# A change to a kernel

A Trainium2 kernel in raw Bass. Each change is traced through the code before it is run; then its result is given, and at the end why.

## The inputs

From the reference program:

~~~python
D_MODEL = 1024
BATCH = 1
SEQ = 1024
DEPTH = 1
D_MIX = D_MODEL
HEAD_DIM = 128
GM_HEADS = 4
GM_WIDTH = GM_HEADS * HEAD_DIM
GM_CHUNK = 128
DN_HEADS = 4
DN_DK = 128
DN_DV = 128
DN_KEY = DN_HEADS * DN_DK
DN_VAL = DN_HEADS * DN_DV
DN_CHUNK = 64
CONV_W = 4
D_IN = 2 * GM_WIDTH + 2 * DN_KEY + 2 * DN_VAL + 2 * DN_HEADS
N_EXPERTS = 32
TOP_K = 4
D_FF = D_MODEL
SWIGLU_LIMIT = 7.0
SWIGLU_ALPHA = 1.702
MOE_BLOCK = 128
EPS = 1e-6
kernel_name = "hymba_gmlp_gdn_moe_layer"
_drawn_inputs = setup_inputs
def setup_inputs(seed: int = 0) -> dict:
    key = jax.random.key(seed)
    ks = jax.random.split(key, 20)
    f32 = jnp.float32
    nrm = lambda k, shape, scale: jax.random.normal(k, shape, f32) * scale
    gain = lambda k, shape: 1.0 + 0.02 * jax.random.normal(k, shape, f32)
    dt = jnp.exp(jax.random.uniform(ks[8], (DEPTH, DN_HEADS), f32, np.log(1e-3), np.log(1e-1)))
    return {
        "x": nrm(ks[0], (BATCH, SEQ, D_MODEL), 1.0),
        "norm_mix_g": gain(ks[1], (DEPTH, D_MODEL)),
        "w_in": nrm(ks[2], (DEPTH, D_MODEL, D_IN), D_MODEL ** -0.5),
        "gm_norm_g": gain(ks[3], (DEPTH, GM_HEADS, HEAD_DIM)),
        "gm_ws": nrm(ks[4], (DEPTH, GM_HEADS, GM_CHUNK, GM_CHUNK), GM_CHUNK ** -0.5),
        "gm_bs": gain(ks[5], (DEPTH, GM_HEADS, GM_CHUNK)),
        "dn_conv_w": nrm(ks[6], (DEPTH, CONV_W, 3 * DN_KEY), CONV_W ** -0.5),
        "dn_a_log": jnp.log(jax.random.uniform(ks[7], (DEPTH, DN_HEADS), f32, 1.0, 16.0)),
        "dn_dt_bias": dt + jnp.log(-jnp.expm1(-dt)),
        "dn_norm_g": gain(ks[9], (DEPTH, DN_DV)),
        "w_out": nrm(ks[10], (DEPTH, D_MIX, D_MODEL), D_MIX ** -0.5),
        "norm_ffn_g": gain(ks[11], (DEPTH, D_MODEL)),
        "router_w": nrm(ks[12], (DEPTH, D_MODEL, N_EXPERTS), D_MODEL ** -0.5),
        "router_b": nrm(ks[13], (DEPTH, N_EXPERTS), 0.01),
        "exp_w_gu": nrm(ks[14], (DEPTH, N_EXPERTS, D_MODEL, 2 * D_FF), D_MODEL ** -0.5),
        "exp_b_gu": nrm(ks[15], (DEPTH, N_EXPERTS, 2 * D_FF), 0.01),
        "exp_w_down": nrm(ks[16], (DEPTH, N_EXPERTS, D_FF, D_MODEL), D_FF ** -0.5),
        "exp_b_down": nrm(ks[17], (DEPTH, N_EXPERTS, D_MODEL), 0.01),
        "final_norm_g": gain(ks[18], (D_MODEL,)),
    }
def setup_inputs(seed=0):
    import zlib
    import numpy as np
    out = dict(_drawn_inputs(seed))
    spreads = {}
    factors = {'gm_norm_g': 2.924, 'exp_b_gu': 8.0, 'exp_b_down': 8.0, 'final_norm_g': 2.9}
    for name, (base, spread) in spreads.items():
        noise = np.random.default_rng([zlib.crc32(name.encode()), seed]).standard_normal(out[name].shape)
        drawn = base * np.exp(spread * noise) if base else spread * noise
        out[name] = __import__('jax').numpy.asarray(drawn.astype(out[name].dtype))
    for name, factor in factors.items():
        out[name] = (out[name] * factor).astype(out[name].dtype)
    return out
~~~

## The kernel

This version passes the check below. Parts that the changes do not touch are left out, as marked.

~~~python
import concourse.bass as bass
from concourse import mybir
from contextlib import ExitStack, contextmanager
D, SEQ, P = 1024, 1024, 128
KT, TT = D // P, SEQ // P
H, W = 4, 512
NE, TOPK, F = 32, 4, 1024
CONV = 4
EPS = 1e-6
LIMIT, ALPHA = 7.0, 1.702
CAP = 256
WIDTHS = (224, 204, 196, 184, 176, 168, 164, 160, 156, 152, 148, 144, 140, 136, 132,
# ... lines 13 to 18 left out
NMORE = SEQ * TOPK // CAP + NE
STRIDE = SEQ + CAP
U0, V0, Q0, Z0, A0 = 0, W, 2 * W, 5 * W, 6 * W
LROWS = NE * STRIDE
HROWS = SEQ + CAP
# ... lines 24 to 38 stand in the diff
    fp32, i32, u32 = mybir.dt.float32, mybir.dt.int32, mybir.dt.uint32
    ALU, ACT, AX = mybir.AluOpType, mybir.ActivationFunctionType, mybir.AxisListType
    ds = bass.ds
    ctx = ExitStack()
    with ctx:
        def sb(name, shape, dt=fp32):
            return ctx.enter_context(nc.sbuf_tensor(name, shape, dt))
        sems = {}
        def S(name, slot=None):
            key = name if slot is None else f"{name}_{slot}"
            if key not in sems:
                sems[key] = nc.alloc_semaphore(name=key)
# ... lines 51 to 62 stand in the diff
        fin_g = sb("fin_g", [P, D])
        gmg = sb("gmg", [P, W])
        dng = sb("dng", [P, P])
        rb = sb("rb", [P, NE])
        alog = sb("alog", [P, H])
        dtb = sb("dtb", [P, H])
        NV = CONV * 12 + KT + H + KT
        vT = sb("vT", [P, NV])
        conv_T, mixg_T, bs_T, ffng_T = vT[:, 0:48], vT[:, 48:56], vT[:, 56:60], vT[:, 60:68]
        bgu_T = sb("bgu_T", [P, NE * 16])
        bd_T = sb("bd_T", [P, NE * KT])
        rw = sb("rw", [P, KT, NE])
        wsT = sb("wsT", [P, H, P])
        small = sb("small", [P, 160])
# ... lines 77 to 90 stand in the diff
            a = used[0] if at is None else at
            if at is None:
                used[0] += cols
            assert a + cols <= AW, (a, cols)
            return arena[:, a:a + cols]
# ... lines 96 to 126 left out
        used[0] = work0
        Pm, nW, EV, QD, LT, AT, Tm, Um, kbg, ke, vb = [[cut(512) for _ in range(2)] for _ in range(11)]
        Sm = cut(512)
        mixT = [r3(cut(1024), KT) for _ in range(2)]
        xh = [cut(1024) for _ in range(2)]
        egl = [small[:, 0:4], small[:, 4:8]]
        oss = [small[:, 8:12], small[:, 12:16]]
        osq = kbg
        oh = [cut(128).rearrange("p (j e) -> p j e", j=TOPK) for _ in range(2)]
# ... lines 136 to 141 stand in the diff
        by_rank, own = cut(NE)[0:NE, :], cut(1)[0:NE, :]
        pick = cut(NMORE * NE).rearrange("p (a b) -> p a b", b=NE)
        part = cut(NMORE * NE).rearrange("p (a b) -> p a b", b=NE)
        tabf = cut(NTAB)
        plan_end = used[0]
        used[0] = 0
        wslot = [r3(cut(4096), KT) for _ in range(6)]
        assert used[0] == 6 * 4096
        used[0] = plan_end
# ... lines 151 to 164 left out
        ps = ctx.enter_context(nc.psum_tensor("ps", [P, 8, 512], fp32))
        def bank(n):
            return ps[:, n, :]
        flat = ps[:].rearrange("p b c -> p (b c)")
# ... lines 169 to 174 stand in the diff
            return ap.unsqueeze(1).broadcast_to([P, n, ap.shape[1]])
        w_in_v = w_in[0].rearrange("(k p) n -> p k n", p=P)
        gu_v = exp_w_gu[0].rearrange("e (k p) (g n) -> e p k g n", p=P, g=2)
        dn_v = exp_w_down[0].rearrange("e (k p) n -> e p k n", p=P)
        def mean_eps(cell, n):
            return nc.vector.tensor_scalar(cell, cell, 1.0 / n, EPS, ALU.mult, ALU.add)
# ... lines 181 to 185 left out
        def _(sp):
            def load_x(t):
                sp.dma_start(xr[:, t, :], x[0, t * P:(t + 1) * P, :]).then_inc(S("x_in", t), 16)
            sp.dma_start(cst[:, 0:C_LV], consts[:, 0:C_LV]).then_inc(S("ident_in"), 16)
# ... lines 190 to 195 left out
            sp.dma_start(cst[:, C_IOTA:NCST], consts[:, C_IOTA:NCST]).then_inc(S("cst_in"), 16)
# ... lines 197 to 199 left out
            sp.dma_start(wuvz[:, :, 512:768], w_in_v[:, :, U0:U0 + 256]).then_inc(S("wu_in"), 16)
# ... lines 201 to 206 left out
            sp.dma_start(wuvz[:, :, 768:1024], w_in_v[:, :, U0 + 256:U0 + W]).then_inc(S("wz_in"), 16)
# ... lines 208 to 213 left out
            sp.dma_start(cst[:, C_LV:C_IOTA], consts[:, C_LV:C_IOTA]).then_inc(S("levels_in"), 16)
# ... lines 215 to 236 left out
            for s in range(2):
                sp.dma_start(LT[s], gb_dram[1, s].rearrange("h p -> (h p)").partition_broadcast(P)).then_inc(S("be_row"), 16)
            sp.wait_ge(S("be_row"), 32)
        @block.gpsimd
        def _(pool):
# ... lines 242 to 247 left out
            def z_gain(t):
                pool.wait_ge(S("z_silu"), t + 1)
                v.tensor_tensor(heads(zs[:, t, :]), heads(zs[:, t, :]), over_heads(dng[:]), ALU.mult).then_inc(S("z_gain"), 1)
            x_root(0)
            pool.wait_ge(S("gmg_in"), 16)
            for t in range(TT):
# ... lines 254 to 258 left out
                v.tensor_tensor(heads(vsq), heads(gv), over_cols(small[:, 16:20]), ALU.mult).then_inc(S("vn_a"), 1)
# ... lines 260 to 267 left out
            def weight_sums(u):
# ... lines 269 to 272 left out
                v.tensor_tensor(sA[0], a21, a22, ALU.add).then_inc(S("sum"), 1)
                pool.wait_ge(S("sum"), 4 * u + 1)
                v.tensor_tensor(sA[1], sA[0], a11, ALU.subtract).then_inc(S("sum"), 1)
                v.tensor_tensor(a21, a11, a21, ALU.subtract).then_inc(S("sum"), 1)
# ... lines 277 to 279 left out
                v.tensor_tensor(sA[2], a12, sA[1], ALU.subtract).then_inc(S("sum"), 1)
# ... lines 281 to 285 left out
            v.tensor_tensor(rw[:], rw[:], over_cols(ffng_T, NE), ALU.mult).then_inc(S("rw_gain"), 1)
# ... lines 287 to 293 left out
        def _(act):
# ... lines 295 to 317 left out
            def decay_exps():
# ... lines 319 to 327 left out
                act.sem_inc(S("ga_exp"), 1)
# ... lines 329 to 338 left out
            def first_decays():
                for s in range(2):
# ... lines 341 to 347 left out
                    a.activation(EV[s], EV[s], ACT.Exp, scale=-1.0).then_inc(S("first_E"), 1)
# ... lines 349 to 361 left out
            for u in range(6):
# ... lines 363 to 365 left out
                a.activation(cb[1][:, CONV - 1:CONV - 1 + 512], bank(7 * u % 6), ACT.Copy).then_inc(S("p1_sb"), 1)
# ... lines 367 to 376 left out
                if 1 <= u <= 4:
                    norm_roots(2 * u - 1)
# ... lines 379 to 385 stand in the diff
                    act.wait_ge(S("sum"), 24)
                silu_half(2 * u + 1, 0)
# ... lines 388 to 391 left out
        def _(pe):
# ... lines 393 to 404 left out
            def x_columns(t):
                if t:
                    pe.wait_ge(S("xn"), t)
                    rows = xn[t % 2]
                else:
                    pe.wait_ge(S("x_in", 0), 16)
                    rows = xr[:, 0, :]
# ... lines 412 to 429 left out
            t_.transpose(ps[:, 3, 0:NV], vec_raw[0:NV, :], ident[0:NV, 0:NV]).then_inc(S("vec_T"), 1)
            for t in range(TT):
                pe.wait_ge(S("xT_free"), 2 * t + 2)
                if t == 1:
                    pe.wait_ge(S("x_rs"), 1)
                    t_.transpose(bank(7)[:, 0:P], small[:, 20:21].broadcast_to([P, P]), ident).then_inc(S("rs_row"), 1)
# ... lines 436 to 480 left out
            for u in range(6):
# ... lines 482 to 497 left out
                if u == 1:
                    pe.wait_ge(S("g_ready"), 1)
                    t_.matmul(bank(6)[:, 0:TT * H], tri, g_all[:].rearrange("p t h -> p (t h)"), start=True, stop=True).then_inc(S("gc_ps"), 1)
# ... lines 501 to 522 left out
        def _(dve):
# ... lines 524 to 528 left out
            for n in ("gv_free", "gu_free", "gt_free", "vn_free", "vec_done"):
                dve.sem_inc(S(n), 1)
            def parameters():
# ... lines 532 to 536 left out
                dve.sem_inc(S("par_done"), 1)
# ... lines 538 to 545 left out
            def x_out(t):
                for hf in range(2):
                    q = 2 * t + hf
                    dve.wait_ge(S("xT"), q + 1)
                    v.tensor_tensor(yT[:, 4 * hf:4 * hf + 4, t * P:(t + 1) * P], heads(bank((0, 1, 7)[q % 3])),
                                    over_cols(mixg_T[:, 4 * hf:4 * hf + 4]), ALU.mult).then_inc(S("xT_free"), 1)
            def column_sums(t):
# ... lines 553 to 559 left out
                v.tensor_tensor(tB[2][:, :, at], tB[1][:, :, at], b21, ALU.subtract).then_inc(S("t_sums"), 1)
            x_out(0)
            x_scale(0)
            for t in range(TT):
                if t + 1 < TT:
# ... lines 565 to 567 left out
                    if t == 1:
                        first = yT[:, :, 0:P]
                        dve.wait_ge(S("rs_row"), 1)
                        v.tensor_tensor(first, first, bank(7)[:, 0:P].unsqueeze(1).broadcast_to([P, KT, P]), ALU.mult).then_inc(S("rs_used"), 1)
# ... lines 572 to 589 left out
                for n in ("gv_free", "gu_free", "gt_free", "vn_free"):
                    dve.sem_inc(S(n), 1)
            dve.wait_ge(S("z_proj"), TT)
            v.tensor_tensor(y_part(0, 1), y_part(1, 1), y_part(0, 1), ALU.subtract).then_inc(S("t_sums"), 1)
# ... lines 594 to 596 left out
            def decays():
# ... lines 598 to 601 left out
                dve.sem_inc(S("ga_y"), 1)
                dve.wait_ge(S("ga_exp"), 1)
                v.tensor_scalar(g_all[:], g_all[:], 0.0, None, ALU.max)
                v.tensor_scalar(be_all[:], be_all[:], 1.0, None, ALU.add)
                v.tensor_scalar(small[:, 24:28], small[:, 24:28], -1.0, None, ALU.mult)
                dve.drain()
                v.tensor_tensor(g_all[:], g_all[:], bx_all[:], ALU.add)
                v.reciprocal(be_all[:], be_all[:])
                dve.drain()
# ... lines 611 to 617 stand in the diff
                dve.drain()
                acc = cacc[s][:, to:to + n]
                v.tensor_scalar(acc, cb[s][:, to:to + n], conv_T[:, c:c + 1], None, ALU.mult)
                for j in range(1, CONV):
                    dve.drain()
                    last = v.scalar_tensor_tensor(acc, cb[s][:, to + j:to + j + n], conv_T[:, 12 * j + c:12 * j + c + 1],
                                                  acc, ALU.mult, ALU.add)
# ... lines 625 to 632 left out
            lo, hi = slice(CONV - 1, CONV - 1 + 512), slice(CONV - 1 + 512, CONV - 1 + 1024)
# ... lines 634 to 684 left out
        def _(sp):
# ... lines 686 to 718 left out
        def _(pool):
            v = nc.gpsimd
            def masked(i, s):
                pool.wait_ge(S("Eb", s), i + 1)
                v.tensor_tensor(heads(EV[s]), heads(EV[s]), over_heads(tri), ALU.mult).then_inc(S("E", s), 1)
            def queries(i, s):
                if i:
                    pool.wait_ge(S("EB", s), i)
                v.tensor_tensor(heads(QD[s]), heads(QD[s]), qkvT[:, 0:4, cols(2 * i + s)], ALU.mult).then_inc(S("QD", s), 1)
            def start(i):
# ... lines 729 to 740 stand in the diff
                    pool.wait_ge(S("o_var", s), i + 1)
                    rsqrt(oss[s]).then_inc(S("o_rs", s), 1)
# ... lines 743 to 747 left out
            def lists(i, s):
                pool.wait_ge(S("dest", s), i + 1)
                t = 2 * i + s
# ... lines 751 to 767 stand in the diff
                else:
                    for s in range(2):
# ... lines 770 to 776 stand in the diff
                if 0 < i < PAIRS - 1:
                    for s in range(2):
# ... lines 779 to 788 left out
        def _(act):
            a = nc.scalar
            def start(i):
                for s in (1, 0):
                    b0 = 4 * s
                    act.wait_ge(S("Bp", s), i)
                    act.wait_ge(S("state"), 2 * i - 1 + s)
                    a.activation(egl[s], heads(bank(b0))[:, :, P - 1], ACT.Exp).then_inc(S("egl", s), 1)
                    a.activation(QD[s], bank(b0), ACT.Exp).then_inc(S("EB", s), 1)
                    act.wait_ge(S("dD", s), i)
                    a.activation(EV[s], EV[s], ACT.Exp).then_inc(S("E_exp", s), 1)
# ... lines 800 to 805 left out
            def hT_copy(i, s, banks=(1, 5)):
                act.wait_ge(S("hT_ps", s), i + 1)
                for half, bk in enumerate(banks):
                    last = a.activation(h_cols(2 * i + s)[:, 4 * half:4 * half + 4, :], heads(bank(bk)), ACT.Copy)
                last.then_inc(S("hT_sb", s), 1)
            def logits(i, s):
                act.wait_ge(S("lg_ps", s), i + 1)
                act.wait_ge(S("h_rs", s), i + 1)
                a.activation(lg[s], bank(4 * s + 1)[:, 0:NE], ACT.Copy, scale=small[:, 28 + s:29 + s]).then_inc(S("lg_sb", s), 1)
            def h_norm(i, s):
                act.wait_ge(S("h_rs", s), i + 1)
                a.activation(mixT[s].rearrange("p a b -> p (a b)"), xh[s], ACT.Copy, scale=small[:, 28 + s:29 + s]
                             ).then_inc(S("h2_ready", s), 1)
            def gate_exp(i, s):
                act.wait_ge(S("rel", s), i + 1)
                a.activation(gx[s][:, 0:TOPK], gx[s][:, 0:TOPK], ACT.Exp, accum_out=gx[s][:, TOPK:TOPK + 1]).then_inc(S("rel_exp", s), 1)
            def finish(i):
# ... lines 823 to 825 left out
                for s in range(2):
                    act.wait_ge(S("vt", s), i + 1)
                    for h in range(H):
                        last = a.activation(vb[s][:, h * P:(h + 1) * P], bank(4 * s + 3)[:, h * P:(h + 1) * P], ACT.Copy,
                                            scale=be_all[:, 2 * i + s, h:h + 1])
                    last.then_inc(S("vb", s), 1)
                for s in range(2):
                    act.wait_ge(S("kt", s), i + 1)
                    for h in range(H):
# ... lines 835 to 851 stand in the diff
                for s in range(2):
                    act.wait_ge(S("vnew", s), i + 1)
                    a.activation(EV[s], bank(4 * s), ACT.Copy).then_inc(S("vn_sb", s), 1)
# ... lines 855 to 866 left out
            for s in range(2):
                if s:
                    act.wait_ge(S("hq_ps"), 1)
                    a.activation(h_cols(2 * PAIRS - 1)[:, 0:4, :], heads(bank(2)), ACT.Copy).then_inc(S("hq_sb"), 1)
# ... lines 871 to 875 left out
                h_norm(PAIRS - 1, s)
        @block.tensor
        def _(pe):
            t_ = nc.tensor
            def four(out_bank, left, right, name, start=True, stop=True):
                for h in range(H):
# ... lines 882 to 893 stand in the diff
                pe.wait_ge(S("vn_sb", s), i)
                pe.wait_ge(S("nwT", s), i)
                for h in range(H):
                    last = t_.transpose(bank(b0)[:, h * P:(h + 1) * P], gc_all[:, c, h:h + 1].broadcast_to([P, P]), ident)
# ... lines 898 to 901 left out
            def h_columns(i, s):
                if s:
                    pe.wait_ge(S("hT_sb", 0), i + 1)
# ... lines 905 to 907 left out
            def logits(i, s):
                pe.wait_ge(S("hT_sb", s), i + 1)
                for k in range(KT):
                    last = t_.matmul(bank(4 * s + 1)[:, 0:NE], h_cols(2 * i + s)[:, k, :], rw[:, k, :], start=(k == 0), stop=(k == KT - 1))
                last.then_inc(S("lg_ps", s), 1)
# ... lines 913 to 916 left out
            def chunk(i):
                def keys(s):
                    b0, c = 4 * s, 2 * i + s
# ... lines 920 to 925 left out
                def queries(s):
                    b0, c = 4 * s, 2 * i + s
# ... lines 928 to 935 left out
                for s in range(2):
                    b0, c = 4 * s, 2 * i + s
# ... lines 938 to 942 left out
                for s in range(2):
                    b0, c = 4 * s, 2 * i + s
# ... lines 945 to 947 left out
                    for h in range(H):
                        last = t_.transpose(bank(b0)[:, h * P:(h + 1) * P], qkvT[:, 4 + h, cols(c)], ident)
                    last.then_inc(S("kt", s), 1)
# ... lines 951 to 981 stand in the diff
                            last.then_inc(S("PU", s), 1)
                    if i and l == 1:
                        for s in range(2):
                            pe.wait_ge(S("AT", s), i + 1)
                        h_columns(i - 1, 0)
# ... lines 987 to 992 stand in the diff
                    pe.wait_ge(S("Ul", s), i + 1)
                    four(bank(4 * s + 3), kbg[s], Um[s], S("wT", s))
                def values(s):
                    for h in range(H):
                        c_ = slice(h * P, (h + 1) * P)
                        t_.matmul(bank(4 * s)[:, c_], Um[s][:, c_], vb[s][:, c_], start=(h == 0), stop=False)
# ... lines 999 to 1094 left out
            pe.wait_ge(S("hT_sb", 0), i + 1)
# ... lines 1096 to 1101 left out
        def _(dve):
            v = nc.vector
            v.memset(count[:], 0.0)
            def start(i):
                for s in (1, 0):
                    b0, c = 4 * s, 2 * i + s
# ... lines 1108 to 1111 left out
                for s in (1, 0):
                    dve.wait_ge(S("Bb", s), i)
                    dve.wait_ge(S("E_exp", s), i)
                    v.tensor_tensor(LT[s], EV[s], bank(4 * s + 3), ALU.mult).then_inc(S("Eb", s), 1)
                dve.drain()
            def h_mean(i, s):
                dve.wait_ge(S("h_ss", s), i + 1)
                mean_eps(small[:, 28 + s:29 + s], D).then_inc(S("h_var", s), 1)
            def chunk(i):
# ... lines 1121 to 1130 stand in the diff
                    v.tensor_tensor(AT[s], EV[s], bank(4 * s + 1), ALU.mult).then_inc(S("AT", s), 1)
# ... lines 1132 to 1144 stand in the diff
                    for s in range(2):
                        b0 = 4 * s
                        if l == 1:
# ... lines 1148 to 1167 stand in the diff
                def states(s):
                    dve.wait_ge(S("kv", s), i + 1)
                    if i:
                        dve.wait_ge(S("egl", s), i)
                    for h in range(H):
                        c_ = slice(h * P, (h + 1) * P)
                        last = v.scalar_tensor_tensor(Sm[:, c_], Sm[:, c_], egl[s][:, h:h + 1], bank(4 * s + 2)[:, c_], ALU.mult, ALU.add)
                    last.then_inc(S("state"), 1)
                def normed(s):
# ... lines 1177 to 1179 left out
                    v.tensor_tensor(heads(vb[s]), heads(bank(4 * s + 1)), over_cols(oss[s]), ALU.mult).then_inc(S("o_norm", s), 1)
# ... lines 1181 to 1185 left out
            def columns(i, s):
# ... lines 1187 to 1191 left out
                v.tensor_copy(mixT[s][:, 4:8, :], heads(bank(4 * s + 1))).then_inc(S("mixT", s), 1)
# ... lines 1193 to 1201 left out
            def best_four(i, s):
# ... lines 1203 to 1207 left out
                v.tensor_scalar(gx[s][:, 0:TOPK], best[s][:, 0:TOPK], best[s][:, 0:1], None, ALU.subtract).then_inc(S("rel", s), 1)
# ... lines 1209 to 1215 left out
                v.tensor_reduce(msk[s], oh[s].rearrange("p j e -> p e j"), AX.X, ALU.add).then_inc(S("mask", s), 1)
            def rows_of(i, s):
# ... lines 1218 to 1234 left out
                dve.sem_inc(S("dest", s), 1)
            for s in range(2):
                v.tensor_tensor(LT[s], EV[s], LT[s], ALU.mult).then_inc(S("Eb", s), 1)
# ... lines 1238 to 1265 left out
            v.tensor_copy(h_cols(2 * i + 1)[:, 4:8, :], heads(bank(3))).then_inc(S("hq_sb"), 1)
# ... lines 1267 to 1269 left out
            part = cst[0:NE, C_PART:C_PART + 1]
# ... lines 1271 to 1280 left out
            v.tensor_scalar(by_rank, rank_at[0:NE, :], own, part, ALU.is_equal, ALU.mult).then_inc(S("order"), 1)
# ... lines 1282 to 1291 left out
        def each_more(eng, first, last):
            left = eng.value_load(tab[0:1, T_ANY:T_ANY + 1], min_val=0, max_val=CAP)
# ... lines 1294 to 1320 left out
        def _(sp):
# ... lines 1322 to 1368 left out
        def _(pool):
# ... lines 1370 to 1375 left out
            def gather(to, tiles):
                pool.sem_inc(S("gathering"), 1)
# ... lines 1378 to 1386 left out
            def scatter(rows, b, n, of=yt):
                pool.wait_ge(S("yt"), b + 1)
                pool.sem_inc(S("scattering"), 1)
                for j in range(-(-n // P)):
                    p = min(P, n - j * P)
                    pool.indirect_dma_start(h_dram, bass.IndirectOffsetOnAxis(ap=rows[0:p, j, 0:1], axis=0),
                                            of[0:p, j, :], None, compute_op=ALU.add).then_inc(S("y_out"), 16)
# ... lines 1394 to 1446 left out
            def all_again():
                pool.sem_inc(S("exp_end"), 1)
                for q in range(2):
                    tile_roots(q, 1)
            with each_more(pool, last_sums, all_again) as i:
# ... lines 1452 to 1458 left out
                pool.sem_inc(S("more_stored"), 1)
        @block.scalar
        def _(act):
# ... lines 1462 to 1501 left out
            def all_again():
                act.sem_inc(S("exp_end"), 1)
# ... lines 1504 to 1510 left out
        def _(pe):
            t_ = nc.tensor
            for g in range(6):
                pe.sem_inc(S("w_used", g), 1)
            pe.sem_inc(S("hT_free"), 1)
# ... lines 1516 to 1589 left out
            with each_more(pe, lambda: None, lambda: pe.sem_inc(S("exp_end"), 1)) as i:
# ... lines 1591 to 1598 left out
        def _(dve):
# ... lines 1600 to 1603 left out
            for m in range(4):
                dve.sem_inc(S("gu_bank", m), 1)
            for r in range(2):
                dve.sem_inc(S("tr_bank", r), 1)
            dve.sem_inc(S("banks_free"), 1)
            def plan_more():
# ... lines 1610 to 1668 left out
                dve.sem_inc(S("more_ready"), 1)
            def rows_in(before, tiles):
                for j in range(tiles):
                    for r in range(2):
                        dve.wait_ge(S("xT_ps", r), before + (j + 1))
                        v.tensor_tensor(xT[:, 4 * r:4 * r + 4, j * P:(j + 1) * P], heads(bank(4 * (1 - j) + r)),
                                        over_cols(ffng_T[:, 4 * r:4 * r + 4]), ALU.mult).then_inc(S("xT_sb"), 1)
                dve.sem_inc(S("xin_free"), 1)
# ... lines 1677 to 1684 left out
            def clamps(b, n, of, between):
                for m in range(8):
                    r = m % 2
                    dve.wait_ge(S("gu_ps", m % 4), 2 * b + m // 4 + 1)
                    if m % 2 == 1:
                        dve.sem_inc(S("w_used", m // 2), 1)
                    if m >= 2:
                        dve.wait_ge(S("hT"), 8 * b + m - 1)
                    v.tensor_scalar(gmn[r][:, 0:n], bank(m % 4)[:, 0:n], of[:, m:m + 1], LIMIT, ALU.add, ALU.min).then_inc(S("gmn", r), 1)
                    v.tensor_scalar(umn[r][:, 0:n], bank(m % 4)[:, CAP:CAP + n], of[:, 8 + m:9 + m], LIMIT, ALU.add, ALU.min)
                    dve.drain()
                    dve.sem_inc(S("gu_bank", m % 4), 1)
# ... lines 1697 to 1699 left out
                    dve.sem_inc(S("um", r), 1)
                    between(m)
            def rows_out_narrow(r):
# ... lines 1703 to 1707 left out
                for q in range(2):
                    half = to[:, 512 * q:512 * (q + 1)]
                    dve.wait_ge(S("yt_ps", q), tiles_to(r + 1))
                    v.tensor_tensor(half, bank(6 + q), bd_row[b % 2][:, 512 * q:512 * (q + 1)], ALU.add).then_inc(S("tr_bank", q), 1)
                dve.drain()
                dve.sem_inc(S("bd_used"), 1)
                v.tensor_scalar(to, to, rec[r][:, 0, 1:2], None, ALU.mult).then_inc(S("yt"), 1)
            def rows_out_main(r, m):
# ... lines 1716 to 1725 left out
                if m == 4:
                    rows_out(1, tiles_to(r), rec[r])
                    dve.drain()
                    dve.sem_inc(S("yt"), 1)
# ... lines 1730 to 1754 left out
            def last_half(q):
                half = slice(512 * q, 512 * (q + 1))
                dve.wait_ge(S("yt_ps", q), TALL)
                v.scalar_tensor_tensor(yt[:, 1, half], bank(6 + q), gate, hg[:, half], ALU.mult, ALU.add).then_inc(S("last_h"), 1)
# ... lines 1759 to 1781 left out
            def all_again():
                dve.sem_inc(S("exp_end"), 1)
# ... lines 1784 to 1787 left out
            with each_more(dve, last_rows, all_again) as i:
# ... lines 1789 to 1796 left out
                dve.sem_inc(S("yt"), 1)
# ... lines 1798 to 1800 left out
def _constants(np):
    i = np.arange(P)
    row, col = i[:, None], i[None, :]
    c = np.zeros((P, NCST), np.float32)
# ... lines 1805 to 1813 stand in the diff
    c[:, C_BLK:C_BLK + NMORE] = np.arange(NMORE)
    c[:, C_HALF], c[:, C_EPS], c[:, C_PART] = -0.5, EPS, i
    rows = np.zeros((P, TT, TOPK, 2), np.int32)
    rows[..., 0] = (np.arange(TT)[None, :] * P + i[:, None])[:, :, None]
    pads = np.zeros((LROWS, 2), np.int32)
# ... lines 1819 to 1845 left out
~~~

## The check

Each version is built for the chip and then run in the instruction-level simulator with its race detector on. The run must end, and the outputs must be finite and agree with the reference within bounds. A version can fail by a data race, a semaphore race, a deadlock, NaN or inf, wrong values, a read of memory that it has not written, or a refusal by the build. The simulator fills memory that was never written with NaN and refuses most reads of bytes that still belong to an earlier tile.

## Change 1, to the kernel above

~~~diff
--- before.py
+++ after.py
@@ -24,15 +24,17 @@
 T_ANY, T_MAIN, T_MORE = 0, 1, 1 + NE
 NTAB = T_MORE + 3 * NMORE
 LEVELS = 7
-PARTS, HB = 5, 64
-C_ID, C_TRI, C_ONE, C_M0T, C_LV = 0, 128, 256, 384, 512
-C_IOTA = C_LV + LEVELS * 128
+HB, QB = 64, 32
+Z = P // QB
+C_ID, C_TRI, C_ONE, C_DIAG, C_LV = 0, 128, 256, 384, 512
+C_IOTA = C_LV + (LEVELS - 1) * 128
 C_WIDTH = C_IOTA + NE
 C_RANK = C_WIDTH + NE
 C_BLK = C_RANK + NE
 C_HALF, C_EPS = C_BLK + NMORE, C_BLK + NMORE + 1
 C_PART = C_EPS + 1
-NCST = C_PART + 1
+C_U0, C_IB, C_HI = C_PART + 1, C_PART + 1 + QB, C_PART + 1 + 2 * QB
+NCST = C_HI + HB
 def program(nc, x, norm_mix_g, w_in, gm_norm_g, gm_ws, gm_bs, dn_conv_w, dn_a_log, dn_dt_bias,
             dn_norm_g, w_out, norm_ffn_g, router_w, router_b, exp_w_gu, exp_b_gu, exp_w_down,
             exp_b_down, final_norm_g, consts, tok_rows, pad_rows, pad_zeros, out, h_dram, h2_dram, list_dram, gb_dram):
@@ -51,12 +53,14 @@
             return sems[key]
         cst = sb("cst", [P, NCST])
         ident, tri, ones = cst[:, 0:128], cst[:, 128:256], cst[:, 256:384]
-        m0t = cst[:, C_M0T:C_M0T + 128]
+        diag = cst[:, C_DIAG:C_DIAG + 128]
+        first_step, ident_b = cst[:, C_U0:C_U0 + QB], cst[:, C_IB:C_IB + QB]
+        upper_hi = cst[:, C_HI:C_HI + HB]
         iota_e, width_r = cst[:, C_IOTA:C_IOTA + NE], cst[:, C_WIDTH:C_WIDTH + NE]
         iota_b = cst[:, C_BLK:C_BLK + NMORE]
         rank_at = cst[:, C_RANK:C_RANK + NE]
         def level(l):
-            return cst[:, C_LV + 128 * l:C_LV + 128 * (l + 1)]
+            return cst[:, C_LV + 128 * (l - 1):C_LV + 128 * l]
         ids_f = sb("ids", [P, TT, TOPK, 2])
         ids = ids_f[:].bitcast(i32)
         gx = [sb(f"gx{s}", [P, 8]) for s in range(2)]
@@ -77,14 +81,13 @@
         g_all, be_all = sb("g_all", [P, TT, H]), sb("be_all", [P, TT, H])
         gc_all, bx_all = sb("gc_all", [P, TT, H]), sb("bx_all", [P, TT, H])
         ab = sb("ab", [P, TT, 2 * H])
-        sub_all = sb("sub_all", [P, TT, H])
         lg = [small[:, 64 + 32 * s:96 + 32 * s] for s in range(2)]
         best = [small[:, 128 + 8 * s:136 + 8 * s] for s in range(2)]
         best_at = [small[:, 144 + 8 * s:152 + 8 * s].bitcast(u32) for s in range(2)]
         dest = sb("dest", [P, TT, TOPK], i32)
         count = sb("count", [P, NE])
         tab = sb("tab", [P, NTAB], i32)
-        AW = 46784
+        AW = 47232
         arena = sb("arena", [P, AW])
         used = [0]
         def cut(cols, at=None):
@@ -136,6 +139,12 @@
         ohr = [cut(128).rearrange("p (j e) -> p j e", j=TOPK) for _ in range(2)]
         msk, rnk = [[cut(32) for _ in range(2)] for _ in range(2)]
         ixf, rkf = [[cut(4) for _ in range(2)] for _ in range(2)]
+        LD = [cut(512) for _ in range(2)]
+        LH = [cut(256) for _ in range(2)]
+        Tc = [ap[:, 0:128] for ap in Tm]
+        Uc = [ap[:, 128:256] for ap in Tm]
+        Th = [ap[:, 256:512] for ap in Tm]
+        mixers_end = used[0]
         used[0] = 6 * 4096
         sc = [cut(NE) for _ in range(10)]
         key = sc[0]
@@ -169,6 +178,10 @@
         PIECES = ((2, 128, 0, 384), (3, 0, 384, 384), (4, 128, 768, 384), (5, 0, 1152, 392))
         def heads(ap):
             return ap.rearrange("p (h c) -> p h c", h=H)
+        def blocks(ap):
+            return ap.rearrange("p (h c) -> p h c", c=QB)
+        def half_blocks(ap):
+            return ap.rearrange("p (h y c) -> p h y c", h=H, c=QB)
         def over_cols(ap, n=P):
             return ap.unsqueeze(2).broadcast_to([P, ap.shape[1], n])
         def over_heads(ap, n=H):
@@ -379,7 +392,6 @@
                     norm_roots(2 * u - 2)
                 if u == 1:
                     act.wait_ge(S("gc_ready"), 1)
-                    a.activation(sub_all[:], g_all[:], ACT.Exp)
                     a.activation(bx_all[:], gc_all[:], ACT.Exp).then_inc(S("ga_egc"), 1)
                 if u == 5:
                     first_decays()
@@ -611,7 +623,6 @@
                 v.tensor_tensor(g_all[:], g_all[:], small[:, 24:28].unsqueeze(1).broadcast_to([P, TT, H]), ALU.mult).then_inc(S("g_ready"), 1)
             def decay_factors():
                 dve.wait_ge(S("ga_egc"), 1)
-                v.scalar_tensor_tensor(sub_all[:], sub_all[:], -1.0, be_all[:], ALU.mult, ALU.mult)
                 v.tensor_tensor(bx_all[:], bx_all[:], be_all[:], ALU.mult).then_inc(S("gates_done"), 1)
             def conv(c, to, n):
                 s = c % 2
@@ -729,12 +740,16 @@
                 for s in (1, 0):
                     masked(i, s)
                     queries(i, s)
-            def first_u(i):
+            def parts_of_L(i):
                 for s in range(2):
                     pool.wait_ge(S("LT", s), i + 1)
-                    v.tensor_tensor(heads(Um[s]), heads(LT[s]), over_heads(m0t), ALU.mult).then_inc(S("U0a", s), 1)
-                    pool.wait_ge(S("U0a", s), i + 1)
-                    v.tensor_tensor(heads(Um[s]), over_heads(ident), heads(Um[s]), ALU.subtract).then_inc(S("U0", s), 1)
+                    v.tensor_tensor(heads(LD[s]), heads(LT[s]), over_heads(diag), ALU.mult).then_inc(S("LD", s), 1)
+                for s in range(2):
+                    upper = LT[s].rearrange("p (h y w c) -> p h y w c", h=H, y=2, w=2)[:, :, :, 1, :]
+                    for h in range(H):
+                        last = v.tensor_tensor(LH[s][:, HB * h:HB * (h + 1)].rearrange("p (y c) -> p y c", y=2), upper[:, h],
+                                               upper_hi.rearrange("p (y c) -> p y c", y=2), ALU.mult)
+                    last.then_inc(S("LH", s), 1)
             def finish(i):
                 for s in range(2):
                     c = 2 * i + s
@@ -751,17 +766,15 @@
                 for j in range(TOPK):
                     pool.indirect_dma_start(list_dram, bass.IndirectOffsetOnAxis(ap=dest[:, t, j:j + 1], axis=0),
                                             ids[:, t, j, :], None).then_inc(S("listed"), 16)
-            def first_t(i):
-                for s in range(2):
-                    if i:
-                        pool.wait_ge(S("TU", s), 5 * i)
-                    v.tensor_tensor(heads(Tm[s]), over_heads(level(0)), over_cols(sub_all[:, 2 * i + s, :]), ALU.mult
-                                    ).then_inc(S("T0", s), 1)
-            first_t(0)
+            for s in range(2):
+                v.memset(Um[s], 0.0)
+                v.memset(Th[s], 0.0)
+            pool.drain()
+            pool.sem_inc(S("zeros"), 1)
             for s in range(2):
                 masked(0, s)
             for i in range(PAIRS):
-                first_u(i)
+                parts_of_L(i)
                 if i:
                     for s in range(2):
                         h_root(i - 1, s)
@@ -770,7 +783,6 @@
                         queries(0, s)
                 finish(i)
                 if i + 1 < PAIRS:
-                    first_t(i + 1)
                     start(i + 1)
                 if i == 1:
                     pool.wait_ge(S("list_pad"), 48)
@@ -835,17 +847,30 @@
                         last = a.activation(kbg[s][:, h * P:(h + 1) * P], bank(4 * s)[:, h * P:(h + 1) * P], ACT.Copy,
                                             scale=bx_all[:, 2 * i + s, h:h + 1])
                     last.then_inc(S("kbg", s), 1)
-                for l in range(2, LEVELS):
+                if i:
                     for s in range(2):
-                        act.wait_ge(S("TU", s), 5 * i + l - 1)
-                        a.activation(Um[s], bank(4 * s), ACT.Copy).then_inc(S("Uc", s), 1)
-                    if i and l in (2, 4):
-                        hT_copy(i - 1, l // 2 - 1)
-                    if i and l in (3, 5):
-                        h_norm(i - 1, l // 2 - 1)
-                    if i and l == 6:
-                        for s in range(2):
-                            logits(i - 1, s)
+                        hT_copy(i - 1, s)
+                        h_norm(i - 1, s)
+                else:
+                    act.wait_ge(S("zeros"), 1)
+                for s in range(2):
+                    act.wait_ge(S("Tl", s), 5 * i + 5)
+                    for z in range(2):
+                        q = slice(QB * z, QB * (z + 1))
+                        last = a.activation(Th[s][q, P * z:P * (z + 1)], Tc[s][q, :], ACT.Copy)
+                    last.then_inc(S("Th", s), 1)
+                    for z in range(Z):
+                        q = slice(QB * z, QB * (z + 1))
+                        a.activation(heads(Um[s])[q, :, q], blocks(Uc[s])[q], ACT.Copy)
+                for s in range(2):
+                    act.wait_ge(S("TP", s), 5 * i + 5)
+                    for z in range(0, Z, 2):
+                        q, hi = slice(QB * z, QB * (z + 1)), slice(QB * (z + 1), QB * (z + 2))
+                        last = a.activation(heads(Um[s])[q, :, hi], blocks(bank(4 * s + 3)[:, 0:P])[q], ACT.Copy)
+                    last.then_inc(S("Uh", s), 1)
+                if i:
+                    for s in range(2):
+                        logits(i - 1, s)
                 for s in range(2):
                     act.wait_ge(S("wT", s), i + 1)
                     a.activation(nW[s], bank(4 * s + 3), ACT.Copy, scale=-1.0).then_inc(S("nwT", s), 1)
@@ -882,12 +907,26 @@
                     c = slice(h * P, (h + 1) * P)
                     last = t_.matmul(out_bank[:, c], left[:, c], right[:, c], start=start, stop=stop)
                 last.then_inc(name, 1)
-            def lower_blocks(out_bank, left, right, l, name):
-                b = 1 << l
+            def diag_blocks(out_bank, left, right, name):
                 for h in range(H):
-                    for z in range(0, P, 2 * b):
-                        lo, hi = slice(h * P + z, h * P + z + b), slice(h * P + z + b, h * P + z + 2 * b)
-                        last = t_.matmul(out_bank[z + b:z + 2 * b, lo], left[:, hi], right[:, lo], start=True, stop=True)
+                    for z in range(Z):
+                        q = slice(QB * z, QB * (z + 1))
+                        last = t_.matmul(out_bank[q, QB * h:QB * (h + 1)], left[:, P * h + QB * z:P * h + QB * (z + 1)],
+                                         right[:, QB * h:QB * (h + 1)], start=True, stop=True)
+                last.then_inc(name, 1)
+            def join_blocks(out_bank, left, right, name):
+                for h in range(H):
+                    for y in range(2):
+                        last = t_.matmul(out_bank[HB * y + QB:HB * (y + 1), QB * h:QB * (h + 1)],
+                                         left[:, HB * h + QB * y:HB * h + QB * (y + 1)], right[:, QB * h:QB * (h + 1)],
+                                         start=True, stop=True)
+                last.then_inc(name, 1)
+            def joined_upper(out_bank, left, right, name):
+                for h in range(H):
+                    for z, c in ((0, 0), (1, 0), (2, 2)):
+                        last = t_.matmul(out_bank[QB * z:QB * (z + 1), QB * h:QB * (h + 1)],
+                                         left[:, P * h + QB * c:P * h + QB * (c + 1)], right[:, QB * h:QB * (h + 1)],
+                                         start=True, stop=True)
                 last.then_inc(name, 1)
             def start(i, s):
                 b0, c = 4 * s, 2 * i + s
@@ -951,31 +990,35 @@
                 for l in range(1, LEVELS):
                     for s in range(2):
                         b0 = 4 * s
-                        pe.wait_ge(S("Tl", s), 6 * i + l)
-                        if l < PARTS:
-                            four(bank(b0 + 2), LT[s], Tm[s], S("LTp", s))
+                        if l < LEVELS - 1:
+                            pe.wait_ge(S("Tl", s), 5 * i + l)
+                        if l == 1:
+                            pe.wait_ge(S("LD", s), i + 1)
+                        if l < LEVELS - 2:
+                            diag_blocks(bank(b0 + 2), LD[s], Tc[s], S("LTp", s))
+                        elif l == LEVELS - 2:
+                            pe.wait_ge(S("LH", s), i + 1)
+                            join_blocks(bank(b0 + 2), LH[s], Tc[s], S("LTp", s))
                         else:
-                            lower_blocks(bank(b0 + 2), LT[s], Tm[s], l, S("LTp", s))
-                        if l == 2:
-                            pe.wait_ge(S("kbg", s), i + 1)
-                            pe.wait_ge(S("ke", s), i + 1)
-                        if l >= 2:
+                            pe.wait_ge(S("Th", s), i + 1)
+                            pe.wait_ge(S("Tx", s), i + 1)
                             for h in range(H):
-                                last = t_.transpose(bank(b0)[:, h * P:(h + 1) * P], Tm[s][:, h * P:(h + 1) * P], ident)
-                            last.then_inc(S("TU", s), 1)
+                                last = t_.matmul(bank(b0 + 2)[HB:P, P * h:P * h + HB], LT[s][:, P * h + HB:P * (h + 1)],
+                                                 Th[s].rearrange("p (z h c) -> p h z c", z=2, c=QB)[:, h], start=True, stop=True)
+                            last.then_inc(S("LTp", s), 1)
                     for s in range(2):
                         b0 = 4 * s
                         if l == 1:
-                            pe.wait_ge(S("U0", s), i + 1)
                             pe.wait_ge(S("vb", s), i + 1)
+                        pe.wait_ge(S("Pl", s), 6 * i + l)
+                        if l < LEVELS - 2:
+                            diag_blocks(bank(b0 + 3), Pm[s], Uc[s], S("TP", s))
+                        elif l == LEVELS - 2:
+                            joined_upper(bank(b0 + 3), Pm[s], Uc[s], S("TP", s))
                         else:
-                            pe.wait_ge(S("Uc", s), 5 * i + l - 1)
-                        pe.wait_ge(S("Pl", s), 6 * i + l)
-                        if l < PARTS:
-                            four(bank(b0 + 3), Um[s], Pm[s], S("TP", s))
-                        elif l < LEVELS - 1:
-                            lower_blocks(bank(b0 + 3), Um[s], Pm[s], l, S("TP", s))
-                        else:
+                            pe.wait_ge(S("Uh", s), i + 1)
+                            pe.wait_ge(S("kbg", s), i + 1)
+                            pe.wait_ge(S("ke", s), i + 1)
                             for h in range(H):
                                 lo, hi = slice(h * P, h * P + HB), slice(h * P + HB, (h + 1) * P)
                                 last = t_.matmul(bank(b0)[0:HB, hi], Pm[s][:, lo], Um[s][:, hi], start=True, stop=True)
@@ -987,6 +1030,7 @@
                     if i and l == 3:
                         h_columns(i - 1, 1)
                     if i and l == 5:
+                        pe.wait_ge(S("hT_sb", 1), i)
                         for s in range(2):
                             logits(i - 1, s)
                 for s in range(2):
@@ -1121,10 +1165,14 @@
                 for s in range(2):
                     dve.wait_ge(S("Gk", s), i + 1)
                     v.tensor_tensor(LT[s], LT[s], bank(4 * s + 2), ALU.mult).then_inc(S("LT", s), 1)
-                    dve.wait_ge(S("T0", s), i + 1)
-                    v.tensor_tensor(Tm[s], Tm[s], bank(4 * s + 2), ALU.mult)
                     dve.drain()
-                    v.tensor_tensor(heads(Tm[s]), heads(Tm[s]), over_heads(ident), ALU.add).then_inc(S("Tl", s), 1)
+                    for z in range(Z):
+                        q = slice(QB * z, QB * (z + 1))
+                        v.tensor_tensor(blocks(Uc[s])[q], heads(LT[s])[q, :, q], over_heads(first_step)[q], ALU.mult)
+                    dve.drain()
+                    v.tensor_tensor(blocks(Uc[s]), blocks(Uc[s]), over_heads(ident_b), ALU.add)
+                    dve.drain()
+                    v.transpose(Tc[s], Uc[s]).then_inc(S("Tl", s), 1)
                 for s in range(2):
                     dve.wait_ge(S("Gq", s), i + 1)
                     dve.wait_ge(S("E", s), i + 1)
@@ -1132,13 +1180,10 @@
                 for l in range(1, LEVELS):
                     for s in range(2):
                         dve.wait_ge(S("LTp", s), 6 * i + l)
-                        if l < PARTS:
-                            v.tensor_tensor(heads(Pm[s]), heads(bank(4 * s + 2)), over_heads(level(l)), ALU.mult).then_inc(S("Pl", s), 1)
-                        elif l < LEVELS - 1:
-                            for z in range(0, P, 2 << l):
-                                last = v.tensor_tensor(heads(Pm[s])[:, :, z:z + (1 << l)], heads(bank(4 * s + 2))[:, :, z:z + (1 << l)],
-                                                       over_heads(level(l)[:, z:z + (1 << l)]), ALU.mult)
-                            last.then_inc(S("Pl", s), 1)
+                        if l < LEVELS - 1:
+                            v.tensor_tensor(Pm[s].rearrange("p (h z c) -> p h z c", h=H, z=Z),
+                                            blocks(bank(4 * s + 2)[:, 0:P]).unsqueeze(2).broadcast_to([P, H, Z, QB]),
+                                            blocks(level(l)).unsqueeze(1).broadcast_to([P, H, Z, QB]), ALU.mult).then_inc(S("Pl", s), 1)
                         else:
                             v.tensor_tensor(heads(Pm[s])[:, :, 0:HB], heads(bank(4 * s + 2))[:, :, 0:HB],
                                             over_heads(level(l)[:, 0:HB]), ALU.mult).then_inc(S("Pl", s), 1)
@@ -1148,20 +1193,19 @@
                             dve.wait_ge(S("kbg", s), i + 1)
                             v.tensor_tensor(heads(ke[s]), heads(bank(b0)), heads(EV[s])[:, :, P - 1:P].broadcast_to([P, H, P]), ALU.mult
                                             ).then_inc(S("ke", s), 1)
-                        if l < PARTS:
+                        if l < LEVELS - 2:
                             dve.wait_ge(S("TP", s), 5 * i + l)
-                            v.tensor_tensor(Tm[s], Tm[s], bank(b0 + 3), ALU.subtract).then_inc(S("Tl", s), 1)
-                        elif l < LEVELS - 1:
+                            v.tensor_tensor(Uc[s], Uc[s], bank(b0 + 3)[:, 0:P], ALU.add)
+                            dve.drain()
+                            v.transpose(Tc[s], Uc[s]).then_inc(S("Tl", s), 1)
+                        elif l == LEVELS - 2:
                             dve.wait_ge(S("TP", s), 5 * i + l)
-                            for z in range(0, P, 2 << l):
-                                rows, lo = slice(z + (1 << l), z + (2 << l)), slice(z, z + (1 << l))
-                                part = heads(Tm[s])[rows, :, lo]
-                                last = v.tensor_tensor(part, part, heads(bank(b0 + 3))[rows, :, lo], ALU.subtract)
-                            last.then_inc(S("Tl", s), 1)
+                            if i == 0:
+                                dve.wait_ge(S("zeros"), 1)
+                            v.transpose(Th[s][QB:HB, 0:P], bank(b0 + 3)[QB:HB, 0:P]).then_inc(S("Tx", s), 1)
                         else:
                             dve.wait_ge(S("PU", s), i + 1)
-                            part = heads(Um[s])[0:HB, :, HB:P]
-                            v.tensor_tensor(part, part, heads(bank(b0))[0:HB, :, HB:P], ALU.subtract).then_inc(S("Ul", s), 1)
+                            v.tensor_copy(heads(Um[s])[0:HB, :, HB:P], heads(bank(b0))[0:HB, :, HB:P]).then_inc(S("Ul", s), 1)
                     if i and l == 1:
                         for s in range(2):
                             h_mean(i - 1, s)
@@ -1805,9 +1849,13 @@
     c[:, C_ID:C_ID + P] = row == col
     c[:, C_TRI:C_TRI + P] = row <= col
     c[:, C_ONE:C_ONE + P] = 1.0
-    for l in range(LEVELS):
-        c[:, C_LV + P * l:C_LV + P * (l + 1)] = ((row >> l) ^ (col >> l) == 1) & (row > col)
-    c[:, C_M0T:C_M0T + P] = ((row ^ col) == 1) & (row < col)
+    for l in range(1, LEVELS):
+        c[:, C_LV + P * (l - 1):C_LV + P * l] = -1.0 * (((row >> l) ^ (col >> l) == 1) & (row > col))
+    c[:, C_DIAG:C_DIAG + P] = row // QB == col // QB
+    near = col[:, 0:QB]
+    c[:, C_U0:C_U0 + QB] = -1.0 * (((row % QB) ^ near == 1) & (row % QB < near))
+    c[:, C_IB:C_IB + QB] = row % QB == near
+    c[:, C_HI:C_HI + HB] = row // QB == 2 * (col[:, 0:HB] // QB)
     c[:, C_IOTA:C_IOTA + NE] = np.arange(NE)
     c[:, C_WIDTH:C_WIDTH + NE] = np.array(WIDTHS)
     c[:, C_RANK:C_RANK + NE] = np.array(ORDER)
~~~

### Trace

1. Hunks in order.
- Constants: C_M0T becomes C_DIAG, six levels instead of seven and negated. U0/IB/HI tails are added; NCST moves.
- cst views: diag, first_step, ident_b, upper_hi; level(l) is shifted by one.
- sub_all removed; AW 46784→47232.
- LD (2×512), LH (2×256) cut; Tc, Uc, Th are Tm columns 0:128, 128:256, 256:512.
- Helpers blocks, half_blocks.
- ACT and DVE phase 1: sub_all instructions dropped.
- Pool: first_u and first_t replaced by parts_of_L (LD, LH) and memsets with `zeros`.
- ACT chunk: level copies `Uc` replaced by Th, diagonal Um, `Uh`; hT_copy, h_norm, logits moved.
- PE: diag_blocks, join_blocks, joined_upper; banks b0+2, b0+3, b0; TU gone; kbg/ke waits moved; hT_sb wait added.
- DVE: Uc seed, 32×32 transposes, Pm expansion, Tx, Ul copy.
- _constants matches the new columns.

2. Space. NMORE = 1024·4/256+32 = 48. C_IOTA = 512+768 = 1280, C_BLK = 1376, C_PART = 1426, U0 = 1427, IB = 1459, HI = 1491, NCST = 1555. Before, C_IOTA was 1408 and NCST also 1555, so cst stays 6220 B. Printed tensors in bytes: arena 188928, cst 6220, fin_g 4096, gmg 2048, dng 512, rb 128, alog and dtb 32, vT 272, bgu_T 2048, bd_T 1024, rw 1024, wsT 2048, small 640, four gate tensors 512, ab 256, ids 256, gx 64, dest 128, count 128, tab 708. The sum is 211072, against about 208 KiB. It fits by about 1,700 B, leaving room for small padding. Arena cuts are partly left out, so the arena's own assert cannot be re-added.

3. Is the seed right? `heads(LT[s])[q, :, q]` times first_step gives minus the pair-superdiagonal of each diagonal block; ident_b adds I. That is U0 = I − LT∘m0t, packed 4×32 columns. `v.transpose(Tc[s], Uc[s])` transposes each 32×32 block independently, as the Trainium skill's VectorE page describes, so Tc holds T blocks. Drains stand after LT, after the product and after the add, closing the same-engine reads. Both SBUF inputs of each quadrant op start in quadrant z.

4. Levels 1–4. diag_blocks writes bank b0+2 rows 32z, columns 32h, with LD zero off the diagonal blocks: L_zz·T_zz. Pm spreads it through level(l), which is zero outside same-block pairs and carries −1. The second diag_blocks gives Pmᵀ·Uc, and DVE adds. The old subtraction and the new sign agree. The Pm operand has three free dimensions (4,4,32), within a 3-D pattern.

5. Level 5. LH takes LT columns 32:64 and 96:128 with rows of blocks 0 and 2, so join_blocks puts L10·T00 at rows 32:64 and L32·T22 at 96:128. level(5) selects (row 1, z=0) and (row 3, z=2); other rows hold finite values from level 4 times zero. joined_upper writes U01 at rows 0:32 and again at 32:64, and U23 at 64:96. ACT copies z=0 and 2 to Um columns 1 and 3; DVE transposes the duplicate into Th[32:64, 0:128] = T10. All correct.

6. Level 6. Th by (z h c): row 0 holds T00 and zeros, row 1 holds T10 and T11, rows 64: zeros from the memset. LT columns 64: times Th give the lower-left 64×64 block of L times the upper-left 64×64 block of T, in rows 64:128 of b0+2. The moving operand is [128, 2, 32] against a 64×64 output; element counts match at 64. Whether the builder insists on equal rank is not settled by the Trainium skill. Pm[:, lo] rows 0:64 are masked zero, over earlier finite data: start flags clear bits, not data. Um[0:64, hi] is zero at i=0 and old finite values later, times zero. PU is already negative, so the copy replaces the subtraction.

7. Counts. Tl: one seed plus l=1..4, so 5 per pair; PE waits 5i+1..5i+5 and ACT 5i+5. LTp: 6 (four diagonal, join, last). Pl: 6. TP: 5, with DVE waiting 5i+1..5i+5. At i=0, 1 and the last pair these close exactly. Th, Tx, Uh, LD, LH and PU are one per pair.

8. Zeroing. Pool memsets, `pool.drain()`, then `zeros`. ACT waits before its first Um/Th write, DVE before its first Tx. PE reads Um and Th only after Uh, Th and Tx. After that the unwritten corners of Um are never touched by printed lines, so zeros persist.

9. Can ACT and DVE collide in bank b0+3 after TP 5i+5? ACT reads rows 0:32 and 64:96, DVE rows 32:64. The PSUM page of the Trainium skill reports different quadrants of one bank as clean. The third, duplicate block in joined_upper is what keeps DVE out of quadrant 0.

10. Removed waits. TU/Uc guarded bank b0 between the `Tm` transposes and ACT's copies of them; b0's first rewrite is now PU, after `pe.wait_ge(S("kbg", s), i + 1)` and ke. U0 gave PE its Um; Uh replaces it. Bank b0+3 is guarded by vb at l=1, and before wT by Uh, Tx and Ul. T0 vanished with its buffer.

11. Reuse across pairs. Pool rewrites LD/LH after LT of pair i+1, which DVE issues after LTp 6i+6. DVE rewrites LT only after LTp, and PE waited on LD and LH before issuing those, so Pool's reads are finished. DVE rewrites Uc after PU; PE had waited on Uh, which follows ACT's reads of Tc and Uc. ACT rewrites Um in pair i+1 after the previous vnew.

12. Deadlock? For i=1, ACT after kbg waits hT_ps(0) from PE l=1, h_rs(0), then hT_ps(1) from PE l=3. PE l=2,3 need only DVE, which needs kbg, `h_ss`, LTp and TP, all given. h_rs follows Pool's parts_of_L and DVE's l=1 h_mean. PE l=3 waits hT_sb(0), already reachable; l=5 waits hT_sb(1) = i. ACT then takes Th, Uh, logits, all fed by PE l≤5. No cycle. Logits into bank 1 could overwrite the second hT half; the added `pe.wait_ge(S("hT_sb", 1), i)` stops that.

13. Are the new constants loaded before use? first_step and upper_hi come with cst_in. Its wait is among lines left out; C_HALF and iota lie in the same piece and were already needed. Hidden uses of removed names cannot be checked.

14. Weighing: no ordering or arithmetic fault is found. The riskiest new access is the shared read of b0+3, closed by the quadrant split and the Uh and Tx waits. The residual doubts are builder acceptance of the 3-D moving operand and the PSUM-source transpose. The forecast is a pass.

Verdict before the run: it passes the check (chance of passing: 80 in 100).

### Result

The version passed the check.

## Why change 1 passed

A near version failed with a data race:

~~~text
PsumBankConflict: PSUM bank conflict (core 0): PE WRITE(ps) and the earlier Activation READ(ps) both use PSUM bank 1, partitions 0-31, and nothing orders them: the earlier instruction is Activation instruction #202 and engine PE is only synchronized with Activation instructions through #200.
Prior Instruction I-2356 : ACT Activation wait:S[hT_ps_1]>=1 out=[dt.float32@arena_set+16512:[[47232, 128], [1024, 4], [1, 128]]] in=[dt.float32@ps_set+512:[[4096, 128], [1, 512]], 0, 1, 0] func=ActivationFunctionType.Copy 
[cut]
~~~

From that version to this one:

~~~diff
--- before.py
+++ after.py
@@ -1031,4 +1031,5 @@
                         h_columns(i - 1, 1)
                     if i and l == 5:
+                        pe.wait_ge(S("hT_sb", 1), i)
                         for s in range(2):
                             logits(i - 1, s)
~~~

The easiest place to break is PSUM bank 1 at l == 5. For s = 1, `hT_copy` reads it on ACT through `banks=(1, 5)`. `logits(i - 1, 0)` then writes `bank(4 * s + 1)[:, 0:NE]`, which is also bank 1, and itself waits only on `hT_sb` slot 0.

In the near version nothing orders those two. The message names an Activation Copy with wait `S[hT_ps_1]>=1` and input offset 512, which is bank 1, against a PE write; PE is synchronized only through Activation #200 and the read is #202. The PE instruction is not printed, but the code leaves one candidate: after the l == 3 `h_columns`, PE writes bank 1 only in the s = 0 logits until it waits on `Th` at l == 6, which ACT raises after both `hT_copy` calls.

The added `pe.wait_ge(S("hT_sb", 1), i)` closes this. That semaphore rises once for each pair but the last, on the bank 5 copy issued after the bank 1 copy, so value i covers pair i - 1.

The kernel before change 1 needed no such line. At l = 5 PE waited for `Uc` to reach 5i + 4, and ACT raised that after its l == 4 `hT_copy`. Change 1 removed that semaphore; the `Uc` it adds is a buffer.

The deciding rule is in the message and the PSUM page: two engines on one bank and quadrant must be ordered.

The trace in hindsight. Step 12 decided it: it named logits, bank 1 and the added wait. One phrase is false if read as the half index: "overwrite the second hT half". Bank 1 holds half 0 of the s = 1 copy; the second half is in bank 5. Step 10 listed `TU/Uc` only as guards of bank b0 and missed that `Uc` also ordered `hT_copy` before the logits. Its "T0 vanished with its buffer" is also wrong: the buffer that `T0` announced, `Tm`, stays and is split into `Tc`, `Uc` and `Th`; what went is its inputs, `sub_all` and the `level(0)` mask. Step 9 calls the duplicate the third block, but in `((0, 0), (1, 0), (2, 2))` it is the second. Step 14 ranked the shared read of b0+3 as the riskiest access, while the near version broke at bank 1. The recounts of steps 2 and 7 hold: 211072 B, NCST 1555, five Tl, six LTp.

The pass settles, for this build and simulator, the 3-D moving operand, the PSUM-source transpose, the arena assert and the `cst_in` wait. Step 13 rested on left-out lines; step 11 used `vnew`, whose increment is not printed. The quadrant split of step 9 was not run on a chip.

To carry over. When a change removes a cross-engine semaphore, list every earlier access on the signalling engine that its wait also ordered, and check each PSUM bank among them for a replacement wait before the other engine's next access to it, read or write.
